# Rotary position embedding applied to every head of a batched tensor

A Trainium2 kernel in Tile, and a series of changes to it. Each change is traced through the code, then its result is given.

The kernel loads `x` into three float32 buffers, `places`, each holding a pair of slabs; a partition holds sixteen consecutive rows, eight for the even slab and eight for the odd one. The cos and sin rows are cast to bfloat16 and spread over all 128 partitions by matmuls with a selection matrix `pick`, which fill `tabs[0]` for even slabs and `tabs[1]` for odd ones. For each pass ScalarE casts the rows in place into `lo`, VectorE writes the cos product into `up`, puts the sin product over `lo` and adds the two with the half-heads swapped, and ScalarE widens `up` back to float32 over the same bytes. The pair is then stored, and the first buffer is loaded again for slabs 6 and 7. Tracked reads and writes of the tiles order the engines, and `keep_in_program_order` fixes the order of the sync-queue DMAs and of the ScalarE copies.

## The reference

~~~python
import numpy as np
def setup_inputs():
    batch, seq, dim = 16, 512, 1024
    num_heads = 16
    return {
        "x": np.random.randn(batch, seq, dim).astype(np.float32),
        "cos": np.random.randn(seq, dim // num_heads // 2).astype(np.float32),
        "sin": np.random.randn(seq, dim // num_heads // 2).astype(np.float32),
        "num_heads": num_heads,
    }
def reference(x: np.ndarray, cos: np.ndarray, sin: np.ndarray, num_heads: int) -> np.ndarray:
    batch, seq, dim = x.shape
    head_dim = dim // num_heads
    half_dim = head_dim // 2
    x = x.reshape(batch, seq, num_heads, head_dim)
    x1, x2 = x[..., :half_dim], x[..., half_dim:]
    cos = cos[None, :, None, :]
    sin = sin[None, :, None, :]
    rotated = np.concatenate([
        x1 * cos - x2 * sin,
        x1 * sin + x2 * cos
    ], axis=-1)
    return rotated.astype(np.float32)
import numpy as _np_drawn
_drawn = setup_inputs
def setup_inputs():
    _np_drawn.random.seed(119921227)
    return _drawn()
~~~

## The kernel

This version passes the check below.

~~~python
import dataclasses
from contextlib import ExitStack
import concourse.bass as bass
import concourse.tile as tile
from concourse import bass_utils, masks, mybir
from concourse._compat import with_exitstack
@with_exitstack
def kernel_body(
    ctx: ExitStack,
    tc: tile.TileContext,
    x: bass.AP,
    cos: bass.AP,
    sin: bass.AP,
    num_heads: int,
    out: bass.AP,
):
    nc = tc.nc
    P = nc.NUM_PARTITIONS
    batch, seq, dim = x.shape
    nh = num_heads
    hd = dim // nh
    half = hd // 2
    bf16 = mybir.dt.bfloat16
    f32 = mybir.dt.float32
    nb = 2
    nslabs = batch // nb
    rpp = nb * seq // P
    W = rpp * dim
    TP = seq // rpp
    TW = rpp * half
    out_flat = out.rearrange("b s h d -> b s (h d)")
    singles = ctx.enter_context(tc.tile_pool(name="singles", bufs=1))
    pairs = ctx.enter_context(tc.tile_pool(name="pairs", bufs=3))
    psum = ctx.enter_context(tc.tile_pool(
        name="psum", bufs=1, space=bass.MemoryType.PSUM))
    def view(t, offset, *dims):
        return dataclasses.replace(t, offset=t.offset + offset,
                                   ap=[t.ap[0], *[list(d) for d in dims]])
    places = [pairs.tile([P, 2 * W], f32, tag="pair", name="pair") for _ in range(3)]
    def here(s, n=1):
        return view(places[s // 2 % 3], s % 2 * W, (1, n * W))
    def there(t, s, n=1):
        return bass.AP(tensor=t.tensor, offset=t.offset + s // 2 * 2 * P * W + s % 2 * W,
                       ap=[[2 * W, P], [1, n * W]])
    def issue(out, in_):
        tc.keep_in_program_order(nc.sync.dma_start(out=out, in_=in_))
    def load(s, n=1, parts=slice(None)):
        issue(here(s, n)[parts], there(x, s, n)[parts])
    def store(s, n=1, parts=slice(None)):
        issue(there(out_flat, s, n)[parts], here(s, n)[parts])
    EVEN, ODD = slice(0, P, 2), slice(1, P, 2)
    load(0)
    cos_sb = singles.tile([TP, TW], f32, tag="cos_sb")
    sin_sb = singles.tile([TP, TW], f32, tag="sin_sb")
    for t, src in ((cos_sb, cos), (sin_sb, sin)):
        issue(t, bass.AP(
            tensor=src.tensor, offset=src.offset, ap=[[TW, TP], [1, TW]]))
    load(1)
    load(2, 2)
    load(4, 2)
    pick = singles.tile([TP, 4 * P], bf16, tag="pick")
    nc.gpsimd.memset(pick, 0.0)
    for h in range(2):
        for g in range(2):
            part = view(pick, (2 * h + g) * P, (TP // 2, 2 * P // TP), (1, TP // 2))
            nc.gpsimd.affine_select(
                out=part, in_=part, compare_op=mybir.AluOpType.not_equal,
                fill=1.0 - 2.0 * g, base=-h, pattern=[[0, 2 * P // TP], [-2, TP // 2]],
                channel_multiplier=1)
    tab1 = singles.tile([TP, 2 * TW], bf16, tag="tab1")
    for i, t in enumerate((cos_sb, sin_sb)):
        nc.gpsimd.tensor_copy(out=view(tab1, i * TW, (1, TW)), in_=t)
    accs, tabs = [], []
    for h in range(2):
        acc = psum.tile([P, 2 * rpp * hd], f32, tag=f"acc{h}", name="acc")
        for i in range(2):
            for f in range(2):
                nc.tensor.matmul(
                    view(acc, i * rpp * hd + f * half, (hd, rpp), (1, half)),
                    view(pick, (2 * h + i * f) * P, (1, P)),
                    view(tab1, i * TW, (half, rpp), (1, half)),
                    start=True, stop=True)
        accs.append(acc)
        tabs.append(singles.tile([P, 2 * rpp * hd], bf16, tag=f"tab{h}", name="tab"))
    nc.vector.tensor_copy(out=tabs[0], in_=accs[0])
    passes = []
    for s in range(nslabs):
        r = 0
        for n in {0: (4, 4), nslabs - 1: (4, 2, 2)}.get(s, (rpp,)):
            passes.append((s, r, n))
            r += n
    def halves(u):
        s, r, n = u
        t = here(s).bitcast(bf16)
        return [view(t, (2 * r + i * n) * dim, (1, n * dim)) for i in range(2)]
    def cast(u):
        s, r, n = u
        copy(halves(u)[0], view(here(s), r * dim, (1, n * dim)))
    def copy(out, in_):
        tc.keep_in_program_order(nc.scalar.copy(out=out, in_=in_))
    for i, u in enumerate(passes):
        s, r, n = u
        if i == 0:
            cast(u)
            cast(passes[1])
            copy(tabs[1], accs[1])
            cast(passes[2])
        elif s > 0:
            for v in passes:
                if v[0] == s + 1:
                    cast(v)
        lo, up = halves(u)
        for t, a in ((up, 0), (lo, rpp * hd)):
            nc.vector.tensor_mul(
                out=t, in0=lo,
                in1=view(tabs[s % 2], a + r * hd, (hd, n), (0, nh), (1, hd)))
        nc.vector.tensor_add(
            out=up, in0=up, in1=view(lo, half, (hd, n * nh), (-half, 2), (1, half)))
        copy(view(here(s), r * dim, (1, n * dim)), up)
        if s == 1:
            for act in (store, load):
                for parts in (EVEN, ODD):
                    act(0 if act is store else 6, 2, parts)
        elif s % 2 and r + n == rpp:
            store(s - 1, 2)
_INS = ['x', 'cos', 'sin', 'num_heads']
_OUTS = [((16, 512, 16, 64), 'float32')]
_NUMBERS = {'num_heads': 16}
def kernel(**inputs):
    import numpy as _np
    import concourse.bacc as _bacc
    import concourse.tile as _tile
    from concourse import mybir as _mybir
    from concourse.bass_utils import run_bass_kernel_spmd as _run
    nc = _bacc.Bacc("TRN2", target_bir_lowering=False, num_devices=1)
    arrays, args = {}, []
    for name in _INS:
        if name in _NUMBERS:
            args.append(_NUMBERS[name])
            continue
        a = _np.ascontiguousarray(inputs[name])
        if a.dtype.kind in "iu":
            a = a.astype(_np.int64)
        arrays[f"in_{name}_dram"] = a
        args.append(nc.dram_tensor(f"in_{name}_dram", a.shape, _mybir.dt.from_np(a.dtype), kind="ExternalInput").ap())
    for i, (shape, dtype) in enumerate(_OUTS):
        dt = _mybir.dt.from_np(_np.dtype(dtype))
        args.append(nc.dram_tensor(f"out_{i}_dram", shape, dt, kind="ExternalOutput").ap())
    with _tile.TileContext(nc) as tc:
        kernel_body(tc, *args)
    r = _run(nc, [arrays], core_ids=[0])
    got = tuple(r.results[0][f"out_{i}_dram"] for i in range(len(_OUTS)))
    return got[0]
~~~

## The check

Each version is built for the chip and then run in the instruction-level simulator with its race detector on. The run must end, and the outputs must be finite and agree with the reference within bounds. A version can fail by a data race (a PSUM bank conflict among them), a semaphore race, a deadlock, NaN or inf, wrong values, a read of memory that it has not written, or a refusal by the build. The simulator fills memory that was never written with NaN and refuses most reads of bytes that still belong to an earlier tile. Tile gives a tile its slot at its first write; tiles of one tag take their slots in the order in which the code first writes them, while other ready work may be reordered; a deadlock over slots is found when the kernel is built.

## Change 1, to the kernel above

~~~diff
--- before.py
+++ after.py
@@ -26,8 +26,9 @@
     nslabs = batch // nb
     rpp = nb * seq // P
     W = rpp * dim
-    TP = seq // rpp
-    TW = rpp * half
+    TP = seq // (2 * rpp)
+    TS = P // TP
+    TW = 2 * rpp * half
     out_flat = out.rearrange("b s h d -> b s (h d)")
     singles = ctx.enter_context(tc.tile_pool(name="singles", bufs=1))
     pairs = ctx.enter_context(tc.tile_pool(name="pairs", bufs=3))
~~~

The change halves `TP` to 32, adds `TS`, and doubles `TW` to 512, so each partition of `cos_sb` and `sin_sb` holds sixteen sequence positions. Two things are to be checked: whether `pick` selects for every output partition the table partition holding its positions, and whether the `tab1` views passed to the matmuls cover the eight positions that each `h` needs.

With `rpp` 8, partition p holds sixteen consecutive rows of a pair, so its positions start at 16·(p % 32), eight for h = 0 and the next eight for h = 1. `TP` 32 and `TW` 512 put positions 16t to 16t+15 on table partition t, so p needs t = p % 32. The fill still walks `(TP // 2, 2 * P // TP), (1, TP // 2)`, eight groups of sixteen columns, and fills where the partition equals 2j + h. Column p therefore selects 2·(p % 16) + h. For h = 0 this equals p % 32 only where p % 32 is 0; p = 1 takes partition 2, positions from 32, in place of 16.

The matmuls read `view(tab1, i * TW, (half, rpp), (1, half))`, the first 256 of 512 columns, for both h. That is positions 16t to 16t+7. At h = 1, p = 0 needs positions 8 to 15 and receives partition 1's 16 to 23.

All operands are finite, so the run ends, with almost every row rotated by another position's angle.

Verdict: it gives wrong values.

Result: the version gave wrong values.

~~~text
output 0 (16, 512, 16, 64): relative error 1.405e+00 (under 2e-2 is asked for); farthest at (7, 13, 15, 38): -10.0625 for 13.447002410888672
~~~

## Change 2, to the kernel above

~~~diff
--- before.py
+++ after.py
@@ -26,8 +26,9 @@
     nslabs = batch // nb
     rpp = nb * seq // P
     W = rpp * dim
-    TP = seq // rpp
-    TW = rpp * half
+    TP = seq // (2 * rpp)
+    TS = P // TP
+    TW = 2 * rpp * half
     out_flat = out.rearrange("b s h d -> b s (h d)")
     singles = ctx.enter_context(tc.tile_pool(name="singles", bufs=1))
     pairs = ctx.enter_context(tc.tile_pool(name="pairs", bufs=3))
@@ -50,26 +51,26 @@
         issue(there(out_flat, s, n)[parts], here(s, n)[parts])
     EVEN, ODD = slice(0, P, 2), slice(1, P, 2)
     load(0)
-    cos_sb = singles.tile([TP, TW], f32, tag="cos_sb")
-    sin_sb = singles.tile([TP, TW], f32, tag="sin_sb")
+    cos_sb = singles.tile([P, TW], f32, tag="cos_sb")
+    sin_sb = singles.tile([P, TW], f32, tag="sin_sb")
     for t, src in ((cos_sb, cos), (sin_sb, sin)):
-        issue(t, bass.AP(
+        nc.vector.memset(t, 0.0)
+        issue(t[::TS], bass.AP(
             tensor=src.tensor, offset=src.offset, ap=[[TW, TP], [1, TW]]))
     load(1)
-    load(2, 2)
-    load(4, 2)
-    pick = singles.tile([TP, 4 * P], bf16, tag="pick")
+    for s in (2, 4):
+        load(s, 2)
+    pick = singles.tile([P, 2 * P], bf16, tag="pick")
     nc.gpsimd.memset(pick, 0.0)
-    for h in range(2):
-        for g in range(2):
-            part = view(pick, (2 * h + g) * P, (TP // 2, 2 * P // TP), (1, TP // 2))
-            nc.gpsimd.affine_select(
-                out=part, in_=part, compare_op=mybir.AluOpType.not_equal,
-                fill=1.0 - 2.0 * g, base=-h, pattern=[[0, 2 * P // TP], [-2, TP // 2]],
-                channel_multiplier=1)
-    tab1 = singles.tile([TP, 2 * TW], bf16, tag="tab1")
+    for g in range(2):
+        part = view(pick, g * P, (TP, P // TP), (1, TP))
+        nc.gpsimd.affine_select(
+            out=part, in_=part, compare_op=mybir.AluOpType.not_equal,
+            fill=1.0 - 2.0 * g, base=0, pattern=[[0, P // TP], [-TS, TP]],
+            channel_multiplier=1)
+    tab1 = singles.tile([P, 2 * TW], bf16, tag="tab1")
     for i, t in enumerate((cos_sb, sin_sb)):
-        nc.gpsimd.tensor_copy(out=view(tab1, i * TW, (1, TW)), in_=t)
+        nc.vector.tensor_copy(out=view(tab1, i * TW, (1, TW)), in_=t)
     accs, tabs = [], []
     for h in range(2):
         acc = psum.tile([P, 2 * rpp * hd], f32, tag=f"acc{h}", name="acc")
@@ -77,8 +78,8 @@
             for f in range(2):
                 nc.tensor.matmul(
                     view(acc, i * rpp * hd + f * half, (hd, rpp), (1, half)),
-                    view(pick, (2 * h + i * f) * P, (1, P)),
-                    view(tab1, i * TW, (half, rpp), (1, half)),
+                    view(pick, i * f * P, (1, P)),
+                    view(tab1, i * TW + h * rpp * half, (half, rpp), (1, half)),
                     start=True, stop=True)
         accs.append(acc)
         tabs.append(singles.tile([P, 2 * rpp * hd], bf16, tag=f"tab{h}", name="tab"))
~~~

The change spreads a 32-row table over every fourth partition of zeroed full-height tiles, shrinks `pick` to two blocks, and chooses the slab parity by a `tab1` column offset. Two things are to be checked: whether partitions outside `t[::TS]` hold finite values when the matmuls read `tab1`, and whether `pick` and the `h * rpp * half` offset give each partition its own positions.

`TS` is 4, so `t[::TS]` names partitions 0, 4, up to 124. `nc.vector.memset(t, 0.0)` writes all 128 partitions first, and the DMA then overwrites 32 of them. The two writes touch the same bytes, so the DMA waits for the memset, and `nc.vector.tensor_copy` into `tab1` waits for both. The other 96 rows are zero in `tab1`, and `pick` is zero there too, so those rows add only 0·0 terms to the 128-row contraction.

Table row t lies on partition 4t with positions 16t to 16t+15. Each `pick` block is four groups of 32 columns, filled where partition − 4j is 0, so column p selects partition 4·(p % 32), whose positions start at 16·(p % 32), the first row of output partition p. The blocks carry +1 and −1, and `i * f * P` takes −1 only for the second half of sin.

`i * TW + h * rpp * half` skips 256 columns, eight positions, for h = 1, which are the odd slab's rows. Both tables hold the positions their slabs need.

Verdict: it passes the check.

Result: the version passed the check.

## Change 3, on top of change 2

~~~diff
--- before.py
+++ after.py
@@ -50,6 +50,13 @@
     def store(s, n=1, parts=slice(None)):
         issue(there(out_flat, s, n)[parts], here(s, n)[parts])
     EVEN, ODD = slice(0, P, 2), slice(1, P, 2)
+    blank = singles.tile([1, 3 * P], f32, tag="blank")
+    nc.vector.memset(view(blank, 0, (1, P)), 0.0)
+    for i, (t, src) in enumerate(((out_flat, None), (cos, 1), (sin, 2))):
+        far = bass.AP(tensor=t.tensor, offset=t.offset, ap=[[P, 1], [1, P]])
+        near = view(blank, i * P, (1, P))
+        tc.keep_in_program_order(nc.scalar.dma_start(
+            out=near if src else far, in_=far if src else near))
     load(0)
     cos_sb = singles.tile([P, TW], f32, tag="cos_sb")
     sin_sb = singles.tile([P, TW], f32, tag="sin_sb")
@@ -84,10 +91,11 @@
         accs.append(acc)
         tabs.append(singles.tile([P, 2 * rpp * hd], bf16, tag=f"tab{h}", name="tab"))
     nc.vector.tensor_copy(out=tabs[0], in_=accs[0])
+    LATE = 3
     passes = []
     for s in range(nslabs):
         r = 0
-        for n in {0: (4, 4), nslabs - 1: (4, 2, 2)}.get(s, (rpp,)):
+        for n in {0: (4, 4), 3: (LATE, rpp - LATE), nslabs - 1: (4, 2, 2)}.get(s, (rpp,)):
             passes.append((s, r, n))
             r += n
     def halves(u):
@@ -108,7 +116,7 @@
             cast(passes[2])
         elif s > 0:
             for v in passes:
-                if v[0] == s + 1:
+                if v[0] == s + 1 and v != (3, 0, LATE):
                     cast(v)
         lo, up = halves(u)
         for t, a in ((up, 0), (lo, rpp * hd)):
@@ -117,7 +125,13 @@
                 in1=view(tabs[s % 2], a + r * hd, (hd, n), (0, nh), (1, hd)))
         nc.vector.tensor_add(
             out=up, in0=up, in1=view(lo, half, (hd, n * nh), (-half, 2), (1, half)))
-        copy(view(here(s), r * dim, (1, n * dim)), up)
+        if s == 1:
+            m = (n - 1) * dim
+            copy(view(here(s), 0, (1, m)), view(up, 0, (1, m)))
+            cast((3, 0, LATE))
+            copy(view(here(s), m, (1, dim)), view(up, m, (1, dim)))
+        else:
+            copy(view(here(s), r * dim, (1, n * dim)), up)
         if s == 1:
             for act in (store, load):
                 for parts in (EVEN, ODD):
~~~

The change adds small early DMAs through `blank`, splits slab 3 into two passes, and places the first one's cast inside slab 1's widening copy. Two things are to be checked: whether the zeros sent to `out_flat` land before the store of the same bytes, and whether every pass, slab 4's included, is cast in place exactly once.

The first 128 floats of `blank` are zeroed and go by the scalar queue to the first 128 elements of `out_flat`. `store(0, 2, EVEN)` writes those bytes from partition 0. Both are writes of one output tensor, so the later one waits for the earlier one's completion and replaces the zeros.

`LATE` 3 gives slab 3 two passes, (3, 0, 3) and (3, 3, 5). The first is cast inside slab 1's widening and the second at slab 2. The branch `elif s > 0:` is entered once per pass, so with s = 3 it runs twice. Each time `v[0] == s + 1` matches (4, 0, 8) and `v != (3, 0, LATE)` lets it through, so `cast((4, 0, 8))` is issued twice ahead of slab 4's multiplies.

The first cast leaves 8192 bfloat16 numbers in bytes 0 to 16383. The second reads float32 words 0 to 4095 from those bytes; word k is the pair 2k, 2k+1, with 2k+1 in its upper half. `lo[k]` becomes nearly x[2k+1] for k below 4096: finite, but the wrong element.

Verdict: it gives wrong values.

Result: the version gave wrong values.

~~~text
output 0 (16, 512, 16, 64): relative error 3.559e-01 (under 2e-2 is asked for); farthest at (9, 50, 11, 21): 6.5 for -12.372306823730469
~~~

## Change 4, to the kernel above

~~~diff
--- before.py
+++ after.py
@@ -26,8 +26,9 @@
     nslabs = batch // nb
     rpp = nb * seq // P
     W = rpp * dim
-    TP = seq // rpp
-    TW = rpp * half
+    TP = seq // (2 * rpp)
+    TS = P // TP
+    TW = 2 * rpp * half
     out_flat = out.rearrange("b s h d -> b s (h d)")
     singles = ctx.enter_context(tc.tile_pool(name="singles", bufs=1))
     pairs = ctx.enter_context(tc.tile_pool(name="pairs", bufs=3))
@@ -83,10 +84,11 @@
         accs.append(acc)
         tabs.append(singles.tile([P, 2 * rpp * hd], bf16, tag=f"tab{h}", name="tab"))
     nc.vector.tensor_copy(out=tabs[0], in_=accs[0])
+    LATE = 4
     passes = []
     for s in range(nslabs):
         r = 0
-        for n in {0: (4, 4), nslabs - 1: (4, 2, 2)}.get(s, (rpp,)):
+        for n in {0: (4, 4), 3: (LATE, rpp - LATE), nslabs - 1: (4, 2, 2)}.get(s, (rpp,)):
             passes.append((s, r, n))
             r += n
     def halves(u):
@@ -105,9 +107,9 @@
             cast(passes[1])
             copy(tabs[1], accs[1])
             cast(passes[2])
-        elif s > 0:
+        elif s > 0 and not r:
             for v in passes:
-                if v[0] == s + 1:
+                if v[0] == s + 1 and v != (3, 0, LATE):
                     cast(v)
         lo, up = halves(u)
         for t, a in ((up, 0), (lo, rpp * hd)):
~~~

The change resizes the table with a smaller `TP` and larger `TW`, splits slab 3 into two passes with `LATE = 4`, and narrows the condition under which casts are issued. Two things are to be checked: whether `pick` and the `tab1` views give each partition its own sequence positions, and whether both passes of slab 3 are cast before their multiplies read `lo`.

`TP` 32 and `TW` 512 put positions 16t to 16t+15 on table partition t, and partition p needs t = p % 32. `pick` fills where the partition equals 2j + h over sixteen j, so column p selects 2·(p % 16) + h, and the `tab1` view starts at the same columns for both h. The angles are wrong for almost every partition, yet finite, so this fault shows only when finished outputs are compared.

`LATE` 4 gives slab 3 the passes (3, 0, 4) and (3, 4, 4). The `cast` calls take `passes[0]` to `passes[2]`, which are slabs 0 and 1, and then the lookahead's `v`. At slab 2 the test `v != (3, 0, LATE)` turns the first pass away, and only (3, 4, 4) is cast.

At s = 3 `lo` is then 4096 bfloat16 read out of raw float32 words. Its even elements are low mantissa halves of random inputs, and about one in 256 has all exponent bits set and reads as NaN. The first `nc.vector.tensor_mul` meets them while the kernel is still running.

Verdict: it produces NaN or inf.

Result: the version produced NaN or inf.

~~~text
NonfiniteError: pair_65 has 979 nan elements, 0.18672943115234375%
~~~

## Change 5, to the kernel above

~~~diff
--- before.py
+++ after.py
@@ -53,10 +53,11 @@
     cos_sb = singles.tile([TP, TW], f32, tag="cos_sb")
     sin_sb = singles.tile([TP, TW], f32, tag="sin_sb")
     for t, src in ((cos_sb, cos), (sin_sb, sin)):
-        issue(t, bass.AP(
+        nc.scalar.dma_start(out=t, in_=bass.AP(
             tensor=src.tensor, offset=src.offset, ap=[[TW, TP], [1, TW]]))
     load(1)
-    load(2, 2)
+    for p in range(2):
+        nc.sync.dma_start(out=here(2, 2)[p::2], in_=there(x, 2, 2)[p::2])
     load(4, 2)
     pick = singles.tile([TP, 4 * P], bf16, tag="pick")
     nc.gpsimd.memset(pick, 0.0)
@@ -98,17 +99,15 @@
         copy(halves(u)[0], view(here(s), r * dim, (1, n * dim)))
     def copy(out, in_):
         tc.keep_in_program_order(nc.scalar.copy(out=out, in_=in_))
+    ahead = list(passes)
+    for _ in range(2):
+        cast(ahead.pop(0))
+    copy(tabs[1], accs[1])
+    cast(ahead.pop(0))
     for i, u in enumerate(passes):
         s, r, n = u
-        if i == 0:
-            cast(u)
-            cast(passes[1])
-            copy(tabs[1], accs[1])
-            cast(passes[2])
-        elif s > 0:
-            for v in passes:
-                if v[0] == s + 1:
-                    cast(v)
+        while ahead and len(passes) - len(ahead) < (i + 2 if s < nslabs - 2 else len(passes)):
+            cast(ahead.pop(0))
         lo, up = halves(u)
         for t, a in ((up, 0), (lo, rpp * hd)):
             nc.vector.tensor_mul(
@@ -117,12 +116,16 @@
         nc.vector.tensor_add(
             out=up, in0=up, in1=view(lo, half, (hd, n * nh), (-half, 2), (1, half)))
         copy(view(here(s), r * dim, (1, n * dim)), up)
-        if s == 1:
-            for act in (store, load):
-                for parts in (EVEN, ODD):
-                    act(0 if act is store else 6, 2, parts)
-        elif s % 2 and r + n == rpp:
-            store(s - 1, 2)
+        if r + n == rpp:
+            if s == 5:
+                for p in range(2):
+                    nc.scalar.dma_start(out=there(out_flat, 4, 2)[p::2], in_=here(4, 2)[p::2])
+            elif s == 7:
+                store(6, 2)
+            elif s < 4:
+                store(s)
+            if s < 2:
+                load(s + 6)
 _INS = ['x', 'cos', 'sin', 'num_heads']
 _OUTS = [((16, 512, 16, 64), 'float32')]
 _NUMBERS = {'num_heads': 16}
~~~

The change moves some DMAs to the scalar queue, draws casts from an `ahead` list, and stores slabs 0 to 3 singly with `load(s + 6)` after each of the first two. Two things are to be checked: whether the `ahead` loop casts every pass once before its multiplies, and whether `load(6)` and `load(7)` overwrite `places[0]` only after the stores have read it.

`passes` has 11 entries: two for slab 0, one each for slabs 1 to 6, three for slab 7. Three casts are issued before the loop. The `while` limit is i + 2 through slab 5: at i = 0 and 1 it is 2 and 3, so nothing is added, and at i = 2 to 6 it admits exactly entry i + 1. At i = 7, slab 6, the limit is 11 and entries 8, 9 and 10 follow. `pop(0)` removes each entry, so every pass is cast once, before the iteration of its multiplies begins.

`here(6)` is the half of `places[0]` that slab 0 used, and `here(7)` is slab 1's half. `store(0)` comes after both widening copies of slab 0, and `load(6)` writes what it reads. The Trainium skill's DMA page says one queue does not order two DMAs, but a completion wait does; the tracked write after read supplies that wait. `store(1)` and `load(7)` stand the same way.

The `[p::2]` halves cover 64 + 64 partitions, and the stores cover all eight slabs.

Verdict: it passes the check.

Result: the version passed the check.

## Change 6, on top of change 5

~~~diff
--- before.py
+++ after.py
@@ -42,13 +42,10 @@
     def there(t, s, n=1):
         return bass.AP(tensor=t.tensor, offset=t.offset + s // 2 * 2 * P * W + s % 2 * W,
                        ap=[[2 * W, P], [1, n * W]])
-    def issue(out, in_):
-        tc.keep_in_program_order(nc.sync.dma_start(out=out, in_=in_))
-    def load(s, n=1, parts=slice(None)):
-        issue(here(s, n)[parts], there(x, s, n)[parts])
-    def store(s, n=1, parts=slice(None)):
-        issue(there(out_flat, s, n)[parts], here(s, n)[parts])
-    EVEN, ODD = slice(0, P, 2), slice(1, P, 2)
+    def load(s, n=1):
+        nc.sync.dma_start(out=here(s, n), in_=there(x, s, n))
+    def store(s, n=1):
+        nc.scalar.dma_start(out=there(out_flat, s, n), in_=here(s, n))
     load(0)
     cos_sb = singles.tile([TP, TW], f32, tag="cos_sb")
     sin_sb = singles.tile([TP, TW], f32, tag="sin_sb")
~~~

The change removes `issue`, `EVEN`, `ODD` and the `parts` argument, leaving loads on the sync queue and putting stores on the scalar queue without `keep_in_program_order`. Two things are to be checked: whether no remaining line needs a removed name or argument, and whether `load(6)` and `load(7)` wait for the scalar-queue stores that read the same bytes.

In the version it starts from, the cos and sin DMAs call `nc.scalar.dma_start` directly, the load of slabs 2 and 3 calls `nc.sync.dma_start` with `[p::2]`, and slabs 4 and 5 leave by two direct scalar-queue DMAs. The remaining calls are `load(0)`, `load(1)`, `load(4, 2)`, `load(s + 6)`, `store(s)` and `store(6, 2)`. Each passes one or two arguments, which the shortened definitions take.

`here(6)` and `here(0)` are the same half of `places[0]`, and `here(7)` and `here(1)` the other half. `store(0)` reads those bytes from the scalar queue and `load(6)` writes them from the sync queue. This write after read is tracked on the tile, so the sync sequencer holds `load(6)` until the store's completion count, whichever queue carried the store.

Ready DMAs may now change places, but an instruction is placed only after those it depends on. The chain runs one way: slab 0's widening copies, `store(0)`, `load(6)`, slab 6's cast. `store(0)` needs `load(0)`, the tables, slab 0's compute and, since the ScalarE copies keep program order, `load(1)` for slab 1's cast, so the waits close no circle.

Verdict: it passes the check.

Result: the version passed the check.

## Change 7, on top of change 2

~~~diff
--- before.py
+++ after.py
@@ -26,9 +26,9 @@
     nslabs = batch // nb
     rpp = nb * seq // P
     W = rpp * dim
-    TP = seq // (2 * rpp)
+    TP = 16
     TS = P // TP
-    TW = 2 * rpp * half
+    TW = seq * half // TP
     out_flat = out.rearrange("b s h d -> b s (h d)")
     singles = ctx.enter_context(tc.tile_pool(name="singles", bufs=1))
     pairs = ctx.enter_context(tc.tile_pool(name="pairs", bufs=3))
@@ -54,33 +54,44 @@
     cos_sb = singles.tile([P, TW], f32, tag="cos_sb")
     sin_sb = singles.tile([P, TW], f32, tag="sin_sb")
     for t, src in ((cos_sb, cos), (sin_sb, sin)):
-        nc.vector.memset(t, 0.0)
-        issue(t[::TS], bass.AP(
-            tensor=src.tensor, offset=src.offset, ap=[[TW, TP], [1, TW]]))
+        tc.keep_in_program_order(nc.scalar.dma_start(out=t[::TS], in_=bass.AP(
+            tensor=src.tensor, offset=src.offset, ap=[[TW, TP], [1, TW]])))
     load(1)
     for s in (2, 4):
-        load(s, 2)
-    pick = singles.tile([P, 2 * P], bf16, tag="pick")
+        for parts in (EVEN, ODD):
+            load(s, 2, parts)
+    i32 = mybir.dt.int32
+    keep = singles.tile([P, 1], i32, tag="keep")
+    nc.gpsimd.iota(keep, pattern=[[0, 1]], base=0, channel_multiplier=1)
+    nc.vector.tensor_single_scalar(keep, keep, TS - 1, op=mybir.AluOpType.bitwise_and)
+    nc.vector.tensor_scalar(keep, keep, 0, -1, op0=mybir.AluOpType.is_equal,
+                            op1=mybir.AluOpType.mult)
+    pick = singles.tile([P, 4 * P], bf16, tag="pick")
     nc.gpsimd.memset(pick, 0.0)
-    for g in range(2):
-        part = view(pick, g * P, (TP, P // TP), (1, TP))
-        nc.gpsimd.affine_select(
-            out=part, in_=part, compare_op=mybir.AluOpType.not_equal,
-            fill=1.0 - 2.0 * g, base=0, pattern=[[0, P // TP], [-TS, TP]],
-            channel_multiplier=1)
+    for e in range(2):
+        for g in range(2):
+            part = view(pick, (2 * e + g) * P + e, (2 * TP, P // (2 * TP)), (2, TP))
+            nc.gpsimd.affine_select(
+                out=part, in_=part, compare_op=mybir.AluOpType.not_equal,
+                fill=1.0 - 2.0 * g, base=0, pattern=[[0, P // (2 * TP)], [-TS, TP]],
+                channel_multiplier=1)
     tab1 = singles.tile([P, 2 * TW], bf16, tag="tab1")
     for i, t in enumerate((cos_sb, sin_sb)):
+        bits = t.bitcast(i32)
+        nc.vector.tensor_tensor(out=bits, in0=bits, in1=view(keep, 0, (0, TW)),
+                                op=mybir.AluOpType.bitwise_and)
         nc.vector.tensor_copy(out=view(tab1, i * TW, (1, TW)), in_=t)
     accs, tabs = [], []
     for h in range(2):
         acc = psum.tile([P, 2 * rpp * hd], f32, tag=f"acc{h}", name="acc")
         for i in range(2):
             for f in range(2):
-                nc.tensor.matmul(
-                    view(acc, i * rpp * hd + f * half, (hd, rpp), (1, half)),
-                    view(pick, i * f * P, (1, P)),
-                    view(tab1, i * TW + h * rpp * half, (half, rpp), (1, half)),
-                    start=True, stop=True)
+                for e in range(2):
+                    nc.tensor.matmul(
+                        view(acc, i * rpp * hd + f * half, (hd, rpp), (1, half)),
+                        view(pick, (2 * e + i * f) * P, (1, P)),
+                        view(tab1, i * TW + (2 * e + h) * rpp * half, (half, rpp), (1, half)),
+                        start=e == 0, stop=e == 1)
         accs.append(acc)
         tabs.append(singles.tile([P, 2 * rpp * hd], bf16, tag=f"tab{h}", name="tab"))
     nc.vector.tensor_copy(out=tabs[0], in_=accs[0])
@@ -123,7 +134,8 @@
                 for parts in (EVEN, ODD):
                     act(0 if act is store else 6, 2, parts)
         elif s % 2 and r + n == rpp:
-            store(s - 1, 2)
+            for parts in (EVEN, ODD) if s == 5 else (slice(None),):
+                store(s - 1, 2, parts)
 _INS = ['x', 'cos', 'sin', 'num_heads']
 _OUTS = [((16, 512, 16, 64), 'float32')]
 _NUMBERS = {'num_heads': 16}
~~~

The change packs the table into sixteen partitions, replaces the memsets by an AND with `keep`, sums two matmuls per output over `e`, and splits more transfers by partition parity. Two things are to be checked: whether partitions of `cos_sb` and `sin_sb` that no DMA fills may be read and reach `tab1` as zeros, and whether each `e` pair accumulates the right positions in `acc`.

`TS` is 8, so the DMA fills partitions 0, 8, up to 120 of `cos_sb`, 16 rows of 1024. The next access is `nc.vector.tensor_tensor(out=bits, in0=bits, ...)`, whose `in0` is the whole tile of 128 partitions. The other 112 hold bytes never written when the AND reads them, and the check fails a version for such a VectorE read, whatever the mask. A chip would take no harm: `keep` is −1 where the partition index & 7 is 0, and 0 elsewhere, so the AND turns stray bits into zeros.

For the `e` pairs, column 32b + 2j + e of the blocks for `e` selects partition 8j, whose positions start at 32j. The offset `(2 * e + h) * rpp * half` adds 16e + 8h, which gives 16·(p % 32) + 8h, as needed. Each column is nonzero for one `e`; `start=e == 0` overwrites and the second matmul accumulates, as the Trainium skill's PSUM page states.

That sum is right, but its input `tab1` is copied after the AND, and the run stops at the AND on `cos_sb`.

Verdict: it reads memory that it has not written, or goes out of bounds.

Result: the version read memory that it had not written, or went out of bounds.

~~~text
RuntimeError: Attempt to read data for sbuf tensor cos_sb_68 (id: 9) accessed memory that's partially uninitialized
~~~

## Change 8, on top of change 2

~~~diff
--- before.py
+++ after.py
@@ -50,6 +50,13 @@
     def store(s, n=1, parts=slice(None)):
         issue(there(out_flat, s, n)[parts], here(s, n)[parts])
     EVEN, ODD = slice(0, P, 2), slice(1, P, 2)
+    blank = singles.tile([1, 3 * P], f32, tag="blank")
+    nc.vector.memset(view(blank, 0, (1, P)), 0.0)
+    for i, (t, src) in enumerate(((out_flat, None), (cos, 1), (sin, 2))):
+        far = bass.AP(tensor=t.tensor, offset=t.offset, ap=[[P, 1], [1, P]])
+        near = view(blank, i * P, (1, P))
+        tc.keep_in_program_order(nc.scalar.dma_start(
+            out=near if src else far, in_=far if src else near))
     load(0)
     cos_sb = singles.tile([P, TW], f32, tag="cos_sb")
     sin_sb = singles.tile([P, TW], f32, tag="sin_sb")
@@ -84,6 +91,8 @@
         accs.append(acc)
         tabs.append(singles.tile([P, 2 * rpp * hd], bf16, tag=f"tab{h}", name="tab"))
     nc.vector.tensor_copy(out=tabs[0], in_=accs[0])
+    PART = 3 * dim
+    LAST = {1: dim, 3: dim // 2}
     passes = []
     for s in range(nslabs):
         r = 0
@@ -94,9 +103,14 @@
         s, r, n = u
         t = here(s).bitcast(bf16)
         return [view(t, (2 * r + i * n) * dim, (1, n * dim)) for i in range(2)]
-    def cast(u):
+    def cast(u, a=0, b=None):
         s, r, n = u
-        copy(halves(u)[0], view(here(s), r * dim, (1, n * dim)))
+        m = (n * dim if b is None else b) - a
+        copy(view(halves(u)[0], a, (1, m)), view(here(s), r * dim + a, (1, m)))
+    def copy_out(u, a=0, b=None):
+        s, r, n = u
+        m = (n * dim if b is None else b) - a
+        copy(view(here(s), r * dim + a, (1, m)), view(halves(u)[1], a, (1, m)))
     def copy(out, in_):
         tc.keep_in_program_order(nc.scalar.copy(out=out, in_=in_))
     for i, u in enumerate(passes):
@@ -106,10 +120,10 @@
             cast(passes[1])
             copy(tabs[1], accs[1])
             cast(passes[2])
-        elif s > 0:
+        elif s > 0 and not r:
             for v in passes:
                 if v[0] == s + 1:
-                    cast(v)
+                    cast(v, PART if v[0] == 3 else 0)
         lo, up = halves(u)
         for t, a in ((up, 0), (lo, rpp * hd)):
             nc.vector.tensor_mul(
@@ -117,12 +131,21 @@
                 in1=view(tabs[s % 2], a + r * hd, (hd, n), (0, nh), (1, hd)))
         nc.vector.tensor_add(
             out=up, in0=up, in1=view(lo, half, (hd, n * nh), (-half, 2), (1, half)))
-        copy(view(here(s), r * dim, (1, n * dim)), up)
         if s == 1:
+            copy_out(u, 0, n * dim - LAST[s])
+            cast((3, 0, rpp), 0, PART)
+            copy_out(u, n * dim - LAST[s])
             for act in (store, load):
                 for parts in (EVEN, ODD):
                     act(0 if act is store else 6, 2, parts)
-        elif s % 2 and r + n == rpp:
+        elif s == 3:
+            copy_out(u, 0, n * dim - LAST[s])
+        else:
+            copy_out(u)
+        if s == 4:
+            copy_out((3, 0, rpp), rpp * dim - LAST[3])
+            store(2, 2)
+        elif s > 4 and s % 2 and r + n == rpp:
             store(s - 1, 2)
 _INS = ['x', 'cos', 'sin', 'num_heads']
 _OUTS = [((16, 512, 16, 64), 'float32')]
~~~

The change adds early `blank` DMAs, casts slab 3 in two parts around `PART`, and divides the widening copies of slabs 1 and 3, delaying slab 3's tail and `store(2, 2)`. Two things are to be checked: whether each partial `copy_out` leaves the unread tail of `up` intact, and whether the two casts of slab 3 together convert every element once from unmodified float32.

A slab takes 32768 bytes per partition; `up` element k lies at byte 16384 + 2k and widens to byte 4k. Slab 1's first `copy_out` ends at element 7168, writing below byte 28672, and the unread tail starts at 30720. Slab 3's ends at 7680, writing below 30720, with its tail from 31744. Both tails survive, and since 4k stays at or below 16384 + 2k, no upward copy passes its own reads. Slab 3's tail stays in `places[1]` while `load` refills `places[0]`; at s = 4 it is widened, and `store(2, 2)` reads after that.

`PART` is 3072. The cast inside slab 1 reads float32 bytes 0 to 12287 and writes 0 to 6143. The lookahead at s = 2 casts elements 3072 to 8191: it reads from byte 12288, untouched so far, and writes 6144 to 16383, behind its reads and clear of the first result. Both are issued ahead of slab 3's multiplies, whose tracked read of `lo` waits for them.

The zeros from `blank` are overwritten by the tracked `store(0, 2, EVEN)`.

Verdict: it passes the check.

Result: the version passed the check.

## Change 9, on top of change 8

~~~diff
--- before.py
+++ after.py
@@ -120,10 +120,10 @@
             cast(passes[1])
             copy(tabs[1], accs[1])
             cast(passes[2])
-        elif s > 0 and not r:
+        elif s > 0:
             for v in passes:
                 if v[0] == s + 1:
-                    cast(v, PART if v[0] == 3 else 0)
+                    cast(v)
         lo, up = halves(u)
         for t, a in ((up, 0), (lo, rpp * hd)):
             nc.vector.tensor_mul(
~~~

The change drops the `not r` condition and the `PART` start, so the lookahead loop casts each pass of the next slab in full. Two things are to be checked: whether each later slab's lookahead cast runs once per pass, and whether the cast of slab 3 issued at slab 2 still finds float32 input in the elements below `PART`.

Under s > 0 the only passes with r above 0 are (7, 4, 2) and (7, 6, 2). For them `v[0] == s + 1` asks for slab 8, which matches nothing in `passes`. Slabs 1 to 6 have one pass each, so the lookahead still takes each later pass once.

In slab 1's iteration, `cast((3, 0, rpp), 0, PART)` runs between the two `copy_out` calls. It reads float32 elements 0 to 3071 of slab 3 and writes their bfloat16 into bytes 0 to 6143. At s = 2 the lookahead calls `cast(v)` on (3, 0, 8), now from element 0 to 8191, and ScalarE copies keep program order, so it follows the first.

Its words 0 to 1535 lie in bytes 0 to 6143, which now hold pairs of bfloat16. Word k is the pair 2k, 2k+1 with 2k+1 in the upper half, so `lo[k]` becomes nearly x[2k+1]. Words from 1536 on are still the inputs. The first 1536 elements of slab 3 in every partition are finite but belong to other elements, and slab 3 is rotated from them.

Verdict: it gives wrong values.

Result: the version gave wrong values.

~~~text
output 0 (16, 512, 16, 64): relative error 2.164e-01 (under 2e-2 is asked for); farthest at (5, 152, 10, 3): -6.625 for 8.889728546142578
~~~

## Change 10, on top of change 8

~~~diff
--- before.py
+++ after.py
@@ -131,10 +131,8 @@
                 in1=view(tabs[s % 2], a + r * hd, (hd, n), (0, nh), (1, hd)))
         nc.vector.tensor_add(
             out=up, in0=up, in1=view(lo, half, (hd, n * nh), (-half, 2), (1, half)))
+        copy(view(here(s), r * dim, (1, n * dim)), up)
         if s == 1:
-            copy_out(u, 0, n * dim - LAST[s])
-            cast((3, 0, rpp), 0, PART)
-            copy_out(u, n * dim - LAST[s])
             for act in (store, load):
                 for parts in (EVEN, ODD):
                     act(0 if act is store else 6, 2, parts)
~~~

The change puts a full widening copy after every pass's add and removes slab 1's split `copy_out` calls with the cast between them. Two things are to be checked: whether slab 3's elements below `PART` are cast before its multiplies read `lo`, and whether each slab's `up` is widened into `here(s)` only while it still holds bfloat16 results.

The casts that touch slab 3 come from the lookahead at s = 2, `cast(v, PART if v[0] == 3 else 0)`, which starts at element 3072 and writes bytes 6144 to 16383 of `lo`. Bytes 0 to 6143 keep raw float32 words 0 to 1535 of `x`. At s = 3 the multiplies read `lo` as 8192 bfloat16, so elements 0 to 3071 are halves of float32 words. The even ones are low mantissa bits of random inputs; about one in 256 has all eight exponent bits set and reads as NaN. `nc.vector.tensor_mul` meets it when it reads `lo`.

The second place breaks too. On slab 0, `copy(view(here(s), r * dim, (1, n * dim)), up)` widens over the bytes of `up`, and the `else` branch's `copy_out(u)` then widens again. By then `up` holds float32 words whose low halves are zero, so the second copy yields zeros and displaced results.

Those values are finite and let the run go on; they would count only in the final comparison. Slab 3's NaN arises during the run and is met first.

Verdict: it produces NaN or inf.

Result: the version produced NaN or inf.

~~~text
NonfiniteError: pair_65 has 737 nan elements, 0.07028579711914063%
~~~

## Change 11, on top of change 8

~~~diff
--- before.py
+++ after.py
@@ -138,14 +138,7 @@
             for act in (store, load):
                 for parts in (EVEN, ODD):
                     act(0 if act is store else 6, 2, parts)
-        elif s == 3:
-            copy_out(u, 0, n * dim - LAST[s])
-        else:
-            copy_out(u)
-        if s == 4:
-            copy_out((3, 0, rpp), rpp * dim - LAST[3])
-            store(2, 2)
-        elif s > 4 and s % 2 and r + n == rpp:
+        elif s % 2 and r + n == rpp:
             store(s - 1, 2)
 _INS = ['x', 'cos', 'sin', 'num_heads']
 _OUTS = [((16, 512, 16, 64), 'float32')]
~~~

The change removes the `copy_out` calls outside slab 1 and the delayed `store(2, 2)`, storing each later pair when its odd slab ends. Two things are to be checked: whether every slab's result in `up` is widened to float32 in `here(s)` before its store, and whether the stores together cover every pair of `out_flat`.

After `nc.vector.tensor_add`, a pass's result is bfloat16 in `up`, the second half of the pass's bytes, and `lo` in the first half holds the sin products. The widening calls left are the two `copy_out` calls under `if s == 1:`, which cover slab 1's elements 0 to 7167 and 7168 to 8191. For slab 0 and slabs 2 to 7 the add is followed only by the store branch, so `here(s)` still holds bfloat16 pairs when the DMA reads it as float32.

Float32 word k of such a pass is the pair 2k, 2k+1, and its value is nearly that of element 2k+1. The first half of each pass is stored as sin products, and the second half, its last word aside, as results from other columns or rows. For slab 4, word 4096 is made of results 0 and 1. All words take the exponent of a finite number, so the outputs are finite.

The stores themselves are complete: `store(0, 2)` in two parities at s = 1, then `store(s - 1, 2)` at s = 3, 5 and 7. Seven of the eight slabs reach `out_flat` unwidened.

Verdict: it gives wrong values.

Result: the version gave wrong values.

~~~text
output 0 (16, 512, 16, 64): relative error 1.240e+00 (under 2e-2 is asked for); farthest at (8, 455, 4, 35): -3.0898241996765137 for 14.53580093383789
~~~

## Change 12, to the kernel above

~~~diff
--- before.py
+++ after.py
@@ -117,12 +117,16 @@
         nc.vector.tensor_add(
             out=up, in0=up, in1=view(lo, half, (hd, n * nh), (-half, 2), (1, half)))
         copy(view(here(s), r * dim, (1, n * dim)), up)
-        if s == 1:
-            for act in (store, load):
-                for parts in (EVEN, ODD):
-                    act(0 if act is store else 6, 2, parts)
-        elif s % 2 and r + n == rpp:
-            store(s - 1, 2)
+        if r + n == rpp:
+            if s == 5:
+                for p in range(2):
+                    nc.scalar.dma_start(out=there(out_flat, 4, 2)[p::2], in_=here(4, 2)[p::2])
+            elif s == 7:
+                store(6, 2)
+            elif s < 4:
+                store(s)
+            if s < 2:
+                load(s + 6)
 _INS = ['x', 'cos', 'sin', 'num_heads']
 _OUTS = [((16, 512, 16, 64), 'float32')]
 _NUMBERS = {'num_heads': 16}
~~~

The change stores slabs 0 to 3 singly, issues `load(s + 6)` after each of the first two, and moves the store of slabs 4 and 5 to the scalar queue in two partition halves. Two things are to be checked: whether `load(6)` and `load(7)` wait until `places[0]` has been stored, and whether the scalar-queue stores wait for the final copies into `here(4, 2)`.

`here(6)` is `places[0]` at offset 0, the bytes of slab 0, and `here(7)` is the other half, the bytes of slab 1. When (0, 4, 4) ends, r + n is 8, so `store(0)` follows both widening copies of slab 0, and `load(6)` follows it. The load writes what the store reads, so it waits for the store's completion; the Trainium skill's DMA page names that wait, and not the shared queue, as what orders two DMAs. After slab 1, `store(1)` and `load(7)` stand the same way. Later stores need only slabs whose loads are earlier on the sync queue, so the waits close no circle.

`here(4, 2)` is all of `places[2]`. Slab 4 is widened at s = 4 and slab 5 by the `copy` just above the stores. The two scalar-queue DMAs read those bytes, a tracked read after write, so each waits for the copies to complete although ScalarE also issues the DMAs. `[p::2]` covers 64 + 64 partitions.

Slabs 0 to 3 leave singly, 4 and 5 here, 6 and 7 by `store(6, 2)`, so all are written once.

Verdict: it passes the check.

Result: the version passed the check.

## Change 13, to the kernel above

~~~diff
--- before.py
+++ after.py
@@ -26,8 +26,9 @@
     nslabs = batch // nb
     rpp = nb * seq // P
     W = rpp * dim
-    TP = seq // rpp
-    TW = rpp * half
+    TP = seq // (2 * rpp)
+    TS = P // TP
+    TW = 2 * rpp * half
     out_flat = out.rearrange("b s h d -> b s (h d)")
     singles = ctx.enter_context(tc.tile_pool(name="singles", bufs=1))
     pairs = ctx.enter_context(tc.tile_pool(name="pairs", bufs=3))
@@ -77,8 +78,8 @@
             for f in range(2):
                 nc.tensor.matmul(
                     view(acc, i * rpp * hd + f * half, (hd, rpp), (1, half)),
-                    view(pick, (2 * h + i * f) * P, (1, P)),
-                    view(tab1, i * TW, (half, rpp), (1, half)),
+                    view(pick, i * f * P, (1, P)),
+                    view(tab1, i * TW + h * rpp * half, (half, rpp), (1, half)),
                     start=True, stop=True)
         accs.append(acc)
         tabs.append(singles.tile([P, 2 * rpp * hd], bf16, tag=f"tab{h}", name="tab"))
~~~

The change resizes the table to 32 rows of sixteen positions and has the matmuls choose slab parity by a `tab1` column offset, with `pick` blocks indexed by `i * f`. Two things are to be checked: whether the `tab1` offset reaches the eight positions belonging to `h`, and whether the `pick` blocks as built select the right table partition for every output partition.

`TP` 32 and `TW` 512 put positions 16t to 16t+15 on table partition t. The view starts at `i * TW + h * rpp * half`, and `h * rpp * half` is 256 columns, eight positions, for h = 1. It reads positions 16t + 8h to 16t + 8h + 7, the right eight of whichever partition is selected.

Output partition p holds positions from 16·(p % 32), so it needs t = p % 32. The fill loop is unchanged: `(TP // 2, 2 * P // TP), (1, TP // 2)` is now eight groups of sixteen columns, filled where the partition equals 2j + h. The matmuls index `i * f * P`, which reaches block 0 and block 1, both built with h = 0, with values +1 and −1. Column p therefore selects t = 2·(p % 16) for both slab parities.

That equals p % 32 only where p % 32 is 0. Partition 2 takes t = 4, positions 64 to 79, in place of 32 to 47, and partition 16 takes t = 0. The tables are finite, so the run ends, with 31 of every 32 partitions rotated by other positions' angles.

Verdict: it gives wrong values.

Result: the version gave wrong values.

~~~text
output 0 (16, 512, 16, 64): relative error 1.400e+00 (under 2e-2 is asked for); farthest at (12, 42, 5, 29): -13.375 for 12.520942687988281
~~~
